# A change to a kernel

A Trainium2 kernel in raw Bass for eight cores. Each change is traced through the code before it is run; then its result is given, and at the end why.

## The inputs

From the reference program:

~~~python
D_MODEL = 1024
BATCH = 1
SEQ = 1024
DEPTH = 1
DN_HEADS = 8
DN_HEAD_DIM = 128
DN_WIDTH = DN_HEADS * DN_HEAD_DIM
CONV_K = 4
CHUNK = 64
S5_WIDTH = D_MODEL // 2
S5_GROUP = 16
S5_GROUPS = S5_WIDTH // S5_GROUP
S5_STATE = 64
EPS = 1e-6
IN_COLS = 4 * DN_WIDTH + 2 * DN_HEADS + 2 * S5_WIDTH + 2 * D_MODEL
kernel_name = 'hybrid_deltanet_s5_adaln_block'
_drawn_inputs = setup_inputs
def setup_inputs(seed: int = 0) -> dict:
    key = jax.random.key(seed)
    ks = jax.random.split(key, 24)
    nrm = jax.random.normal
    L_, D_ = DEPTH, D_MODEL
    dt_dn = jnp.exp(jax.random.uniform(ks[4], (L_, DN_HEADS), minval=np.log(1e-3), maxval=np.log(1e-1)))
    lam_re = -0.5 + 0.01 * nrm(ks[8], (L_, S5_GROUPS, S5_STATE))
    lam_im = jnp.broadcast_to(np.pi * jnp.arange(S5_STATE, dtype=jnp.float32), (L_, S5_GROUPS, S5_STATE))
    return {
        'x': nrm(ks[0], (BATCH, SEQ, D_)),
        'c': nrm(ks[1], (BATCH, D_)),
        'w_ada': nrm(ks[2], (L_, D_, 3 * D_)) * (0.5 * D_ ** -0.5),
        'b_ada': 0.01 * nrm(ks[3], (L_, 3 * D_)),
        'w_in': nrm(ks[5], (L_, D_, IN_COLS)) * D_ ** -0.5,
        'dn_conv_w': nrm(ks[6], (L_, CONV_K, 3 * DN_WIDTH)) * CONV_K ** -0.5,
        'dn_a_log': jnp.log(jax.random.uniform(ks[7], (L_, DN_HEADS), minval=1.0, maxval=16.0)),
        'dn_dt_bias': dt_dn + jnp.log(-jnp.expm1(-dt_dn)),
        'dn_norm_w': 1.0 + 0.02 * nrm(ks[9], (L_, DN_HEAD_DIM)),
        'w_proj_a': nrm(ks[10], (L_, DN_WIDTH, D_)) * DN_WIDTH ** -0.5,
        's5_lambda_re': lam_re,
        's5_lambda_im': lam_im,
        's5_log_dt': jax.random.uniform(ks[11], (L_, S5_GROUPS), minval=np.log(1e-3), maxval=np.log(1e-1)),
        's5_b_re': nrm(ks[12], (L_, S5_GROUPS, S5_STATE, S5_GROUP)) * (2 * S5_GROUP) ** -0.5,
        's5_b_im': nrm(ks[13], (L_, S5_GROUPS, S5_STATE, S5_GROUP)) * (2 * S5_GROUP) ** -0.5,
        's5_c_re': nrm(ks[14], (L_, S5_GROUPS, S5_GROUP, S5_STATE)) * S5_STATE ** -0.5,
        's5_c_im': nrm(ks[15], (L_, S5_GROUPS, S5_GROUP, S5_STATE)) * S5_STATE ** -0.5,
        's5_d': nrm(ks[16], (L_, S5_WIDTH)),
        's5_glu_w': nrm(ks[17], (L_, S5_WIDTH, S5_WIDTH)) * S5_WIDTH ** -0.5,
        's5_glu_b': 0.01 * nrm(ks[18], (L_, S5_WIDTH)),
        'w_proj_b': nrm(ks[19], (L_, S5_WIDTH, D_)) * S5_WIDTH ** -0.5,
        'w_out': nrm(ks[20], (L_, D_, D_)) * D_ ** -0.5,
        'final_norm_w': 1.0 + 0.02 * nrm(ks[21], (D_,)),
    }
def setup_inputs(seed=0):
    import zlib
    import numpy as np
    out = dict(_drawn_inputs(seed))
    spreads = {}
    factors = {'b_ada': 8.0,
     'dn_norm_w': 22.071,
     's5_lambda_re': 64.0,
     's5_lambda_im': 43.816,
     's5_log_dt': 54.088,
     's5_b_re': 54.088,
     's5_b_im': 62.424,
     's5_c_re': 54.032,
     's5_c_im': 60.472,
     's5_glu_b': 64.0,
     'final_norm_w': 7.864,
     's5_glu_w': 3.725}
    for name, (base, spread) in spreads.items():
        noise = np.random.default_rng([zlib.crc32(name.encode()), seed]).standard_normal(out[name].shape)
        drawn = base * np.exp(spread * noise) if base else spread * noise
        out[name] = __import__('jax').numpy.asarray(drawn.astype(out[name].dtype))
    for name, factor in factors.items():
        out[name] = (out[name] * factor).astype(out[name].dtype)
    return out
~~~

## The kernel

This version passes the check below. Parts that the changes do not touch are left out, as marked.

~~~python
from contextlib import ExitStack
import concourse.bass as bass
from concourse import mybir
CORES = 8
P = 128
D = 1024
T = 1024
OWN = T // CORES
HEADS, HD = 8, 128
KT = D // P
NT = T // P
HALF = T // 2
CONV_K = 4
QW = OWN + CONV_K
S5W, GROUPS, GI, PS = 512, 32, 16, 64
CT = S5W // P
CG = P // GI
STEP = 8
NCH = T // STEP
OC = OWN // STEP
NB = NT - 1
EPS = 1e-6
CW = 512
SUB = 16
# ... lines 25 to 34 left out
TILE_U, TILE_ZB, TILE_GLU, TILE_PB = 0, 4, 8, 10
# ... lines 36 to 54 left out
RX, RA = 3, 2
# ... lines 56 to 62 left out
SPLIT = [n for n in range(TILE_U, TILE_ZB)] + sorted(tile_of_head(t, s) for t in range(HEADS) for s in "qkv")
# ... lines 64 to 68 left out
def build_program(nc, a, out, y_dram, g_dram):
    ctx = ExitStack()
    with ctx:
# ... lines 72 to 74 left out
            return ctx.enter_context(nc.semaphore(name))
        sb = sb_in(ctx)
        cst = sb("cst", [P, NCONST, P])
        raw = sb("raw", [P, RW, D])
# ... lines 79 to 84 stand in the diff
        ident = cst[:, IDENT, :]
        w_landed = [sem(f"w_landed{n}") for n in range(RL)]
        w_hi, w_lo, w_lo_dve, w_used = sem("w_hi"), sem("w_lo"), sem("w_lo_dve"), sem("w_used")
# ... lines 88 to 99 left out
        def wait_read(eng, t):
            if t in SPLIT:
                wait_lo(eng, t)
            else:
                eng.wait_ge(w_used, t + 1)
# ... lines 105 to 114 left out
        def split_hi(act, t):
            wait_landed(act, t)
            n = SPLIT.index(t)
            if n >= RS:
                act.wait_ge(w_used, SPLIT[n - RS] + 1)
            act.activation(w_parts(t)[0], raw_of(t), ACT.Copy).then_inc(w_hi, 1)
        def split_lo(eng, t):
            eng.wait_ge(w_hi, SPLIT.index(t) + 1)
            hi, lo = w_parts(t)
            ins = eng.tensor_tensor(lo, raw_of(t), hi.bitcast(F32), ALU.subtract)
            ins.then_inc(w_lo_dve if t in LO_ON_DVE else w_lo, 1)
# ... lines 126 to 143 left out
        LR, LI, DTT, TH, LDT, NN, SN, SH, CC, MAG, T_A, T_B, DEN = range(13)
        Q = lambda n: q[:, n, :]
        s5_in, par, par_act, bb_done = sem("s5_in"), sem("par"), sem("par_act"), sem("bb_done")
# ... lines 147 to 151 left out
        def s5_sines(act):
            act.wait_ge(par, PAR_ANGLE)
            act.activation(Q(MAG), Q(LDT), ACT.Exp).then_inc(par_act, 1)
            act.activation(Q(SN), Q(TH), ACT.Sin).then_inc(par_act, 1)
            act.activation(Q(SH), Q(TH), ACT.Sin, scale=0.5).then_inc(par_act, 1)
        def s5_magnitudes(act):
            for k in range(OC):
                act.activation(mgk[:, k, :], Q(LDT), ACT.Exp, scale=float(STEP * k)).then_inc(par_act, 1)
            for k in range(NB):
                act.activation(mgk2[:, k, :], Q(LDT), ACT.Exp, scale=float(OWN * k)).then_inc(par_act, 1)
        def s5_params_pool(pool, bscr):
# ... lines 163 to 169 left out
            def link(ins):
                n[0] += 1
                ins.then_inc(bb_done, 1)
                pool.wait_ge(bb_done, n[0])
# ... lines 174 to 182 left out
        def s5_links(dve, n):
            def link(ins):
                n[0] += 1
                ins.then_inc(par, 1)
# ... lines 187 to 205 left out
        def s5_factor(dve, link, n, are, aim):
            tt = dve.tensor_tensor
            dve.wait_ge(par_act, 4)
            link(tt(Q(T_A), Q(SH), Q(SH), ALU.mult))
            link(dve.tensor_scalar(Q(CC), Q(T_A), -2.0, 1.0, ALU.mult, ALU.add))
            link(tt(are[:, 1, :], Q(MAG), Q(CC), ALU.mult))
            link(tt(aim[:, 1, :], Q(MAG), Q(SN), ALU.mult))
            link(dve.memset(are[:, 0, :], 1.0))
            link(dve.memset(aim[:, 0, :], 0.0))
            link(tt(Q(T_A), Q(LR), Q(LR), ALU.mult))
            link(tt(Q(T_B), Q(LI), Q(LI), ALU.mult))
            link(tt(Q(DEN), Q(T_A), Q(T_B), ALU.add))
            link(dve.reciprocal(Q(DEN), Q(DEN)))
            link(dve.tensor_scalar(Q(NN), are[:, 1, :], 1.0, None, ALU.subtract))
            link(tt(Q(T_A), Q(NN), Q(LR), ALU.mult))
            link(tt(Q(T_B), aim[:, 1, :], Q(LI), ALU.mult))
            link(tt(Q(T_A), Q(T_A), Q(T_B), ALU.add))
            link(tt(Q(T_A), Q(T_A), Q(DEN), ALU.mult))
            link(tt(Q(T_B), aim[:, 1, :], Q(LR), ALU.mult))
            link(tt(Q(TH), Q(NN), Q(LI), ALU.mult))
# ... lines 226 to 238 stand in the diff
                bi = aim[:, m:m + 1, :].to_broadcast([P, m, GROUPS])
                x0, x1 = pw[:, 0, 0:m, :], pw[:, 1, 0:m, :]
                link(tt(x0, sr, br, ALU.mult))
                link(tt(x1, si, bi, ALU.mult))
                link(tt(are[:, m + 1:2 * m + 1, :], x0, x1, ALU.subtract))
                link(tt(x0, sr, bi, ALU.mult))
                link(tt(x1, si, br, ALU.mult))
                link(tt(aim[:, m + 1:2 * m + 1, :], x0, x1, ALU.add))
            lo_, hi_ = slice(0, PS), slice(PS, P)
            for dst, rows, src, sgn in ((ua, lo_, are, 1.0), (ua, hi_, aim, 1.0), (va, lo_, aim, -1.0), (va, hi_, are, 1.0),
                                        (ca, lo_, are, 1.0), (ca, hi_, aim, -1.0), (cb, lo_, aim, -1.0), (cb, hi_, are, -1.0)):
                m = dst.shape[1]
                link(dve.tensor_scalar(dst[rows, :, :], src[rows, 0:m, :], sgn, None, ALU.mult))
# ... lines 252 to 258 stand in the diff
            bada = s1("bada", [P, 2 * KT])
            modT = s1("modT", [P, 2 * KT])
            mask = s1("mask", [P, NT])
            ss = s1("ss", [P, NT])
            rstd = s1("rstd", [P, NT])
            mhalf = s1("mhalf", [P, 1])
            x_in = [sem(f"x_in{n}") for n in range(RX)]
# ... lines 266 to 270 left out
            x_t, xT_done = sem("x_t"), sem("xT_done")
# ... lines 272 to 274 left out
            def h_lo(eng, k):
                eng.wait_ge(hH_done, k + 1)
                ins = eng.tensor_tensor(hL[:, k, :], xT[:, k, :], hH[:, k, :].bitcast(F32), ALU.subtract)
                ins.then_inc(hL_pool if k in HL_POOL else hL_dve, 1)
            p1 = s1("p1", [P, GROUPS, STEP + 1, GI])
# ... lines 280 to 282 left out
            tab2 = s1("tab2", [P, 2, GROUPS, STEP])
            dta = s1("dta", [P, 3, HEADS])
            baH = s1("baH", [P, KT, 2 * HEADS], F32R)
            baL = s1("baL", [P, KT, 2 * HEADS], F32R)
            xT_place = xT[:, :, :].rearrange("p k t -> p (k t)")
            un = xT_place[:, 0:P * GROUPS].rearrange("p (g j i) -> p g j i", j=STEP, i=GI)
# ... lines 289 to 297 stand in the diff
            bscr = early[:, 2 * P * STEP:3 * P * STEP].rearrange("p (a g i) -> p a g i", a=2, i=GI)
            rot = q[:, 0:4, :]
            dtb, alog, ea = (dta[:, n, :] for n in range(3))
            ct2, st2 = (tab2[:, n, :, :] for n in range(2))
            PcPs = tab2[:, :, :, :].rearrange("p a g c -> p (a g c)")[:, 0:2 * GROUPS * NB].rearrange("p (a g b) -> p a g b", a=2, b=NB)
            baW = mg0[:, :, :].rearrange("p g c -> p (g c)")[:, 0:KT * 2 * HEADS].rearrange("p (k c) -> p k c", k=KT)
            spots = areR[:, :, :].rearrange("p g c -> p (g c)")
# ... lines 305 to 308 left out
            dg = un[:, :, :, :].rearrange("p g j i -> p g (j i)")
            XO = mgk[:, :, :].rearrange("p k g -> p (k g)")[:, 0:GROUPS * (OC - 1)].rearrange("p (g c) -> p g c", g=GROUPS)
            yo = [t[0:OC, :, :, :].rearrange("c a g i -> c (a g i)").rearrange("c (j g i) -> c j g i", j=STEP, g=CG) for t in (s5b, s5c)]
            flat = lambda t: t.rearrange("p g c -> p (g c)")
            half2 = lambda t: (flat(t[:, :, :])[:, n * 512:(n + 1) * 512].rearrange("p (g c) -> p g c", g=GROUPS) for n in range(2))
# ... lines 314 to 320 stand in the diff
            names = ("s5tab", "s5_rev", "un_done", "ug_full", "ug_done", "w_ready", "wT_full", "w1_done", "X_full",
                     "own_done", "pre_done", "J_full", "state", "p_done", "K_full", "ksb_done", "ksb_d", "dg_zero", "y_full",
                     "yo_done", "ba_in", "baH_done", "baL_done", "ba_full", "ba_copied", "J_copied", "ba_t", "ba_nat", "col_act", "col_dve", "col_pe")
            (s5tab, s5_rev, un_done, ug_full, ug_done, w_ready, wT_full, w1_done, X_full, own_done, pre_done, J_full, state,
             p_done, K_full, ksb_done, ksb_d, dg_zero, y_full, yo_done, ba_in, baH_done, baL_done, ba_full, ba_copied, J_copied, ba_t, ba_nat,
# ... lines 326 to 332 left out
            v4 = lambda t: t[:, :, :].rearrange("p g (k i) -> p g k i", i=GI)
            wt2 = s5c[:, :, :, :].rearrange("p a g i -> p (a g i)").rearrange("p (g c) -> p g c", g=CG)
            Bb = lambda c, i: s5b[:, c, g8(i), :].unsqueeze(2).to_broadcast([P, CG, STEP, GI])
            Av = lambda t, i: t[:, :, g8(i)].rearrange("p k g -> p g k").unsqueeze(3).to_broadcast([P, CG, STEP, GI])
# ... lines 337 to 343 stand in the diff
                step(eng.tensor_tensor(p1[:, g8(i), :, :], C(0, STEP + 1), A(ca, STEP + 1), ALU.mult))
                step(eng.tensor_tensor(pt, C(1, STEP), A(cb, STEP), ALU.mult))
                eng.tensor_tensor(p1[:, g8(i), 0:STEP, :], p1[:, g8(i), 0:STEP, :], pt, ALU.add)
                step(eng.tensor_tensor(s5c[:, 1, g8(i), :], s5c[:, 1, g8(i), :], cb[:, STEP, g8(i)].unsqueeze(2).to_broadcast([P, CG, GI]), ALU.mult))
                step(eng.tensor_tensor(p1[:, g8(i), STEP, :], p1[:, g8(i), STEP, :], s5c[:, 1, g8(i), :], ALU.add))
            with nc.Block() as block:
                @block.sync
                def _(sp):
# ... lines 352 to 358 left out
                    for n in range(2):
                        sp.dma_start(xr[:, n, :], a["x"][n]).then_inc(x_in[n], 16)
                    sp.dma_start(cst[:, :, :], a["cst"]).then_inc(k_in, 16)
                    sp.dma_start(xr[:, 2, :], a["x"][2]).then_inc(x_in[2], 16)
# ... lines 363 to 366 left out
                        load_ada(f)
                    sp.dma_start(mask[:, :], a["mask"]).then_inc(mask_in, 16)
                    for f in range(2, 4):
# ... lines 370 to 376 stand in the diff
                    for t in range(RW, TILE_LATE):
                        load_w(sp, t)
                    for i in range(CT):
# ... lines 380 to 382 left out
                        for jr in range(STEP):
                            sp.dma_start(dg[jr * GI:(jr + 1) * GI, g8(i), (STEP - 1 - jr) * GI:P],
                                         taps_at[i % NK][0:GI, :, 0:(jr + 1) * GI]).then_inc(dg_in[i % NK], 16)
                    for n in range(NK):
                        sp.wait_ge(dg_in[n], 16 * STEP * CT // NK)
                    load_w(sp, TILE_LATE)
                    for i in range(CT):
                        sp.wait_ge(yo_done, 2 * i + 2)
                        sp.dma_start(y_dram.rearrange("(c j) x -> c j x", j=STEP)[:, :, i * P:(i + 1) * P],
                                     yo[i % NY].rearrange("c j g i -> c j (g i)")).then_inc(y_stored[i % NY], 16)
                    for n in range(NY):
                        sp.wait_ge(y_stored[n], 16 * CT // NY)
                    sp.wait_ge(g_stored, 16)
                @block.scalar
                def _(act):
                    act.dma_start(cT[:, :], a["cT"]).then_inc(small_in, 16)
                    act.dma_start(bada[:, :], a["bada"]).then_inc(small_in, 16)
                    def evict_x(n):
                        act.wait_ge(x_t, n + 1)
                        if n + RX < NT:
                            act.dma_start(xr[:, n % RX, :], a["x"][n + RX]).then_inc(x_in[n % RX], 16)
                        act.activation(xT[:, :, n * P:(n + 1) * P], ps[:, 2 * (n % 2):2 * (n % 2) + 2, :].rearrange("p a (k t) -> p (a k) t", k=4),
                                       ACT.Copy).then_inc(xT_done, 1)
                    for n in range(NT):
                        act.wait_ge(x_in[n % RX], 16 * (n // RX + 1))
                        if n:
                            act.wait_ge(sq_done, n)
                        act.activation(ps[:, 6:8, :].rearrange("p a b -> p (a b)"), xr[:, n % RX, :], ACT.Square, accum_out=ss[:, n:n + 1]).then_inc(sq_done, 1)
                        if n >= 1:
# ... lines 412 to 419 stand in the diff
                        act.wait_ge(mod_done, 5 * (half + 1))
                        for k in range(k0, k0 + KT // 2 + 1):
                            if k < k0 + KT // 2:
# ... lines 423 to 426 left out
                    act.wait_ge(xT_done, NT)
                    scaled_and_split(0)
                    split_hi(act, 0)
# ... lines 430 to 444 stand in the diff
                        act.wait_ge(wT_full, i + 1)
                        if i >= 1:
                            act.wait_ge(X_full, i)
                        for n in range(2):
# ... lines 449 to 455 stand in the diff
                            act.activation(taps_at[i % NK][0:GI, 4 * n:4 * n + 4, :], ps[0:GI, 6 + n, :].rearrange("p (g c) -> p g c", g=4), ACT.Copy).then_inc(ksb_done, 1)
                    act.wait_ge(ba_full, 1)
                    act.activation(baT, ps[0:2 * HEADS, 4:6, :].rearrange("p a b -> p (a b)"), ACT.Copy).then_inc(ba_copied, 1)
                    act.wait_ge(J_full, 1)
                    act.activation(rr[:, :, 1:OC], ps[:, 1, 0:GROUPS * (OC - 1)].rearrange("p (g c) -> p g c", g=GROUPS), ACT.Copy).then_inc(J_copied, 1)
# ... lines 461 to 466 left out
                    for i in range(CT):
# ... lines 468 to 470 left out
                        for n in range(2):
                            act.activation(yo[i % NY][:, :, 4 * n:4 * n + 4, :].rearrange("c j g i -> c g j i"),
                                           ps[0:OC, 4 + 2 * (i % 2) + n, :].rearrange("c (g j i) -> c g j i", g=4, j=STEP), ACT.Copy).then_inc(yo_done, 1)
# ... lines 474 to 480 left out
                def _(pool):
# ... lines 482 to 494 left out
                    def step(ins):
                        m[0] += 1
                        ins.then_inc(p_done, 1)
                        pool.wait_ge(p_done, m[0])
                    pool.wait_ge(par, PAR_DONE)
# ... lines 500 to 506 stand in the diff
                    pool.memset(mg0[:, :, 0:1], 0.0).then_inc(s5_rev, 1)
                    pool.wait_ge(par_act, PAR_ACT)
                    pool.tensor_copy(mg0[:, :, 1:OC], mgk[:, 1, :].unsqueeze(2).to_broadcast([P, GROUPS, OC - 1])).then_inc(s5_rev, 1)
                    pool.wait_ge(ug_full, 8)
                    pool.memset(dg[:, :, :], 0.0).then_inc(dg_zero, 1)
                    for i in range(1, CT):
                        if i == 1:
                            pool.wait_ge(s5tab, NDVE)
# ... lines 515 to 521 stand in the diff
                    pool.wait_ge(wT_full, CT)
                    pool.tensor_tensor(d1[:, :, 1:OC], XO, ct[:, :, 1:OC], ALU.mult).then_inc(s5_rev, 1)
                    pool.wait_ge(J_copied, 1)
                    pool.tensor_tensor(rr[:, :, 1:OC], rr[:, :, 1:OC], st_[:, :, 1:OC], ALU.mult).then_inc(s5_rev, 1)
                    pool.wait_ge(s5_rev, 4)
                    pool.tensor_tensor(d1[:, :, 1:OC], d1[:, :, 1:OC], rr[:, :, 1:OC], ALU.add).then_inc(s5_rev, 1)
                @block.tensor
                def _(pe):
                    def transpose_x(n):
# ... lines 531 to 533 left out
                        for k in range(KT):
                            tr = pe.transpose(ps[:, 2 * (n % 2) + k // 4, k % 4 * P:(k % 4 + 1) * P], xr[:, n % RX, k * P:(k + 1) * P], ident)
                        tr.then_inc(x_t, 1)
# ... lines 537 to 557 left out
                    for t in range(TILE_U, TILE_ZB):
                        wait_lo(pe, t)
                        for kk in range(2):
                            k = 2 * (t - TILE_U) + kk
                            pe.wait_ge(hL_pool if k in HL_POOL else hL_dve, len([n for n in range(k + 1) if (n in HL_POOL) == (k in HL_POOL)]))
                            for jr in range(STEP):
                                mm = product3(pe, ps[:, jr, :], hH[:, k, STEP - 1 - jr::STEP], hL[:, k, STEP - 1 - jr::STEP],
                                              *(w[:, kk * CW:(kk + 1) * CW] for w in w_parts(t)), k == 0, k == KT - 1)
                        mm.then_inc(w_used, 1)
                    pe.wait_ge(un_done, STEP)
                    for b in range(8):
                        for n in range(4):
                            tr = pe.transpose(ps[:, b, n * P:(n + 1) * P], un[:, 4 * b + n, :, :].rearrange("p j i -> p (j i)"), ident)
                        tr.then_inc(ug_full, 1)
# ... lines 572 to 591 stand in the diff
                            mm = pe.matmul(ps[0:GI, 6 + n // 4, n % 4 * P:(n % 4 + 1) * P], bbst[:, gr, :],
                                           p1[:, gr, 0:STEP, :].rearrange("p k i -> p (k i)"), start=True, stop=True)
                        mm.then_inc(K_full, 1)
                    def chunk_states(i):
# ... lines 596 to 598 left out
                        for n in range(CG):
                            mm = pe.matmul(ps[:, 2 + n // 4, n % 4 * P:(n % 4 + 1) * P], w1[:, n, :], ug[:, i * CG + n, :], start=True, stop=True)
                        mm.then_inc(X_full, 1)
                    def decay_and_beta(i):
                        if i == 0:
                            pe.wait_ge(baL_done, 1)
                        for k in range(i * KT // CT, (i + 1) * KT // CT):
# ... lines 606 to 615 left out
                    pe.wait_ge(own_done, CT)
                    pe.matmul(ps[:, 1, 0:GROUPS * (OC - 1)], cst[:, JSWAP, :], flat(XO), start=True, stop=True).then_inc(J_full, 1)
                    pe.wait_ge(pre_done, 4 * CT)
# ... lines 619 to 636 left out
                    for n in range(NK):
                        pe.wait_ge(dg_in[n], 16 * STEP * CT // NK)
                    pe.wait_ge(ksb_done, 2 * CT)
# ... lines 640 to 642 left out
                    pe.matmul(ps[:, 3, :], cst[:, JSWAP, :], flat(t2), start=True, stop=True).then_inc(J_full, 1)
# ... lines 644 to 656 left out
                def _(dve):
                    def normalise(n):
                        dve.wait_ge(sq_done, n + 1)
                        dve.tensor_scalar(ss[:, n:n + 1], ss[:, n:n + 1], 1.0 / D, EPS, ALU.mult, ALU.add).then_inc(ms_done, 1)
                        dve.wait_ge(rstd_done, n + 2)
                        dve.tensor_scalar(xr[:, n % RX, :], xr[:, n % RX, :], rstd[:, n:n + 1], None, ALU.mult).then_inc(xn_done, 1)
                    def column_block(f):
                        m, half = ADA[f]
                        dve.wait_ge(ada_used, 2 * f + 2)
                        dve.tensor_tensor(pick[:, :, :], ps[:, 4 + f % 2, :].rearrange("p (q d) -> p q d", q=4),
                                          cst[:, IDENT:IDENT + 1, :].to_broadcast([P, 4, P]), ALU.mult).then_inc(ada_out, 1)
# ... lines 668 to 673 left out
                    dve.tensor_copy(cB[:, :, :], cT[:, :].unsqueeze(2).to_broadcast([P, KT, P])).then_inc(cB_done, 1)
                    def one_plus_scale(half, n):
                        dve.wait_ge(mod_done, n - 1)
                        sc = modT[:, KT + 4 * half:KT + 4 * half + 4]
# ... lines 678 to 696 stand in the diff
                        xk = xT[:, k, :].rearrange("p (n t) -> p n t", n=NT)
                        dve.scalar_tensor_tensor(xk, mask[:, :].unsqueeze(2).to_broadcast([P, NT, P]), modT[:, k:k + 1], xk, ALU.mult, ALU.add).then_inc(hf_done, 1)
                    for k in range(KT // 2):
                        shifted(k)
                        if k:
# ... lines 702 to 707 stand in the diff
                        shifted(k)
# ... lines 709 to 745 stand in the diff
                        tt(v4(dgw), Bb(0, i), Av(ua, i), ALU.mult).then_inc(w_ready, 1)
                        if i == 0:
                            tt(v4(tmp), Bb(1, i), Av(va, i), ALU.mult).then_inc(w_ready, 1)
                            dve.wait_ge(w_ready, 2)
                            tt(v4(dgw), v4(dgw), v4(tmp), ALU.add).then_inc(w_ready, 1)
                            dve.wait_ge(w_ready, 3)
                    def taps(i):
                        if i >= 1:
                            dve.wait_ge(ksb_d, i)
# ... lines 755 to 768 stand in the diff
                            m[0] += 1
                            tt(dst[:, :, OC - 1 - k], src[:, :, k], mgk[:, k, :], ALU.mult).then_inc(s5tab, 1)
                    for k in range(NB):
                        for dst, src in ((are2R, ct2), (aim2R, st2)):
# ... lines 773 to 778 stand in the diff
                            powers(i + 1)
                        taps(i)
                        dve.wait_ge(X_full, i + 1)
                        X = ps[:, 2:4, :].rearrange("p a (g c) -> p (a g) c", g=4)
                        dve.tensor_copy(XO[:, g8(i), :], X[:, :, NCH - OC:NCH - 1]).then_inc(own_done, 1)
                        Xb = X[:, :, 0:NB * OC].rearrange("p g (b c) -> p g b c", c=OC)
                        for n, power in enumerate((areR, aimR)):
                            tt(pr, Xb, power[:, g8(i), :].unsqueeze(2).to_broadcast([P, CG, NB, OC]), ALU.mult).then_inc(pre_done, 1)
# ... lines 787 to 790 left out
                    def state_step(ins):
                        n_state[0] += 1
                        ins.then_inc(state, 1)
# ... lines 794 to 813 left out
                    dve.tensor_tensor(z, ba[:, :, HEADS:2 * HEADS].rearrange("p n h -> p h n"),
                                      dtb.unsqueeze(2).to_broadcast([P, HEADS, NT]), ALU.add).then_inc(ba_nat, 1)
# ... lines 816 to 820 left out
                    dve.scalar_tensor_tensor(g, az, -1.0,
                                             ea.unsqueeze(2).to_broadcast([P, HEADS, NT]), ALU.mult, ALU.mult).then_inc(col_dve, 1)
# ... lines 823 to 836 left out
        with ExitStack() as c4:
# ... lines 838 to 856 left out
            with nc.Block() as block:
# ... lines 858 to 868 left out
                def _(pe):
# ... lines 870 to 880 left out
                    for t in range(TILE_ZB, TILE_GLU):
# ... lines 882 to 885 left out
                        mm.then_inc(w_used, 1)
# ... lines 887 to 891 left out
                    for t in range(TILE_GLU, TILE_PB):
# ... lines 893 to 896 left out
                        mm.then_inc(w_used, 1)
# ... lines 898 to 904 left out
                    for t in range(TILE_PB, TILE_DN):
# ... lines 906 to 909 left out
                        mm.then_inc(w_used, 1)
                @block.scalar
                def _(act):
# ... lines 913 to 918 left out
                    act.wait_ge(w_used, TILE_GLU)
# ... lines 920 to 928 left out
                    act.wait_ge(w_used, TILE_DN)
# ... lines 930 to 934 left out
                def _(dve):
                    dve.tensor_tensor(hO[:, :, :], hH[:, :, T - OWN:T].bitcast(F32), hL[:, :, T - OWN:T].bitcast(F32), ALU.add).then_inc(own_ready, 1)
                    dve.wait_ge(gate_in, 48)
                    dve.tensor_copy(cB[:, :, :], cT[:, :].unsqueeze(2).to_broadcast([P, KT, P])).then_inc(cB4_done, 1)
# ... lines 939 to 947 left out
                    dve.wait_ge(w_used, TILE_PB)
# ... lines 949 to 967 left out
        with ExitStack() as c5:
# ... lines 969 to 978 left out
            Y = [s5(f"Y{n}", [P, NT, P]) for n in range(2)]
# ... lines 980 to 993 left out
            flat = lambda t: t[:, :, :].rearrange("p n d -> p (n d)")
# ... lines 995 to 1017 left out
            AB, LB, SB, CB = 2, 4, 6, 7
# ... lines 1019 to 1057 left out
            def own_unit(pe, block_no, u):
# ... lines 1059 to 1064 left out
                if u % 2 == 1:
                    mm.then_inc(w_used, 1)
            def head_unit(pe, t, u):
# ... lines 1068 to 1079 left out
                if k == KT - 1:
                    if s != "q" and half == 0:
                        mm.then_inc(S["half_full"], 1)
                    else:
                        mm.then_inc(w_used, 1)
            def projection_unit(pe, i):
# ... lines 1086 to 1095 left out
                if n:
                    mm.then_inc(w_used, 1)
# ... lines 1098 to 1106 left out
            with nc.Block() as block:
                @block.sync
                def _(sp):
                    sp.dma_start(cw[:, :, :], a["conv"]).then_inc(S["cw_in"], 16)
                    sp.dma_start(eye16[:, :], a["eye16"]).then_inc(S["cw_in"], 16)
                    def load_decay(h):
# ... lines 1113 to 1115 left out
                        sp.dma_start(flat(rg[h % 2]), g_dram[h * NT:(h + 1) * NT, :].rearrange("n t -> (n t)").unsqueeze(0).to_broadcast([P, T])).then_inc(S["rg_in"][h % 2], 16)
# ... lines 1117 to 1272 left out
                def _(act):
                    def evict(h, s, half):
# ... lines 1275 to 1277 left out
                        else:
                            act.wait_ge(w_used, tile_of_head(h, s) + 1)
# ... lines 1280 to 1335 left out
                    def own(block_no):
                        name = OWN_BLOCKS[block_no]
                        act.wait_ge(w_used, tile_of_own(block_no) + OWN_TILES)
# ... lines 1339 to 1500 left out
                def _(dve):
# ... lines 1502 to 1535 left out
                    def system(h, g):
# ... lines 1537 to 1541 left out
                        for n in range(GT):
                            c = GT * g + n
                            ins = dve.scalar_tensor_tensor(N_[:, c, :], rg[h % 2][:, c, :], csc[:, h % 2, C3, c:c + 1], ps[:, AB + g, n * P:(n + 1) * P],
                                                           ALU.mult, ALU.mult)
                        ins.then_inc(a_free[g], 1)
# ... lines 1547 to 1556 left out
                    def blocks_inverse(h):
                        dve.wait_ge(S["n16_done"], 5 * (h + 1))
                        dve.tensor_copy(X16[:, :, :], eye16[:, :].unsqueeze(1).to_broadcast([P, NT, SUB])).then_inc(S["sub_done"], 1)
                    def substitution(h, i):
# ... lines 1561 to 1564 left out
                        tt(row16(w), row16(w), N16[:, :, i:w].to_broadcast([P, NT, w]), ALU.mult).then_inc(S["sub_done"], 1)
# ... lines 1566 to 1584 left out
                    def second_x(h):
                        for g in range(NQ):
                            dve.wait_ge(y_done[g], (NL - 1) * h + 1)
                            for k in range(2):
                                ins = dve.transpose(diag32(X, g, k, 32 * k), diag32(Y[h % 2], g, 2 * k, 64 * k))
                            ins.then_inc(x_done[g], 1)
                    def level_y(h, l):
                        for g in range(NQ):
                            dve.wait_ge(y_lev[g], (NL - 1) * h + l)
                            Yh, new = Y[h % 2], lev_y(g)
                            if l == 1:
                                yv = quad(Yh, g).rearrange("p n (q two b) -> p (n q) two b", two=2, b=SUB)[:, :, 1, :]
                                ins = tt(yv, yv, new.rearrange("p n (q b) -> p (n q) b", b=SUB), ALU.add)
                            elif l == 2:
                                for k in range(2):
                                    ins = dve.tensor_copy(diag32(Yh, g, 2 * k, 64 * k + 32), new[32 * k:32 * k + 32, :, 32 * k:32 * k + 32])
                            else:
                                ins = dve.tensor_copy(quad(Yh, g)[0:PS, :, PS:P], new[0:PS])
                            ins.then_inc(y_done[g], 1)
# ... lines 1604 to 1623 left out
                    def done_heads(s):
# ... lines 1625 to 1635 left out
                        elif s in (4, 5):
                            dve.wait_ge(S["ro_done"], 1)
                            dve.wait_ge(S["on_done"], 2)
                            for k in range(GT * (s - 4), min(GT * (s - 3), heads)):
                                ins = dve.scalar_tensor_tensor(Oall[:, k, :], Oall[:, k, :], ro[:, k:k + 1], zraw[:, k * HD:(k + 1) * HD],
                                                               ALU.mult, ALU.mult)
                            ins.then_inc(S["on_done"], 1)
# ... lines 1643 to 1718 left out
        with ExitStack() as c7:
# ... lines 1720 to 1743 left out
            with nc.Block() as block:
# ... lines 1745 to 1752 left out
                def _(pe):
# ... lines 1754 to 1760 left out
                    mm.then_inc(w_used, 1)
# ... lines 1762 to 1767 left out
                    for t in range(TILE_OUT, NTILES):
# ... lines 1769 to 1774 left out
                        mm.then_inc(w_used, 1)
# ... lines 1776 to 1796 left out
                def _(dve):
# ... lines 1798 to 1802 left out
                    dve.scalar_tensor_tensor(yb[:, :], gtan[:, D:2 * D], 1.0, yb[:, :], ALU.add, ALU.mult).then_inc(Z["mb7_done"], 1)
                    wait_z(dve, "ro_done", 2)
                    dve.scalar_tensor_tensor(Oall[:, LH, :], Oall[:, LH, :], ro[:, LH:], zraw[:, LH * HD:], ALU.mult, ALU.mult).then_inc(Z["on_done"], 1)
                    dve.wait_ge(w_used, TILE_OUT)
# ... lines 1807 to 1812 left out
                    dve.wait_ge(w_used, NTILES)
# ... lines 1814 to 1819 left out
                    dve.tensor_scalar(ss7[:, :], ss7[:, :], 1.0 / D, EPS, ALU.mult, ALU.add).then_inc(Z["res_dve"], 1)
# ... lines 1821 to 1877 left out
    for core in range(CORES):
# ... lines 1879 to 1898 left out
~~~

## The check

Each version is built for the chip and then run in the instruction-level simulator with its race detector on. The run must end, and the outputs must be finite and agree with the reference within bounds. A version can fail by a data race, a semaphore race, a deadlock, NaN or inf, wrong values, a read of memory that it has not written, or a refusal by the build. The simulator fills memory that was never written with NaN and refuses most reads of bytes that still belong to an earlier tile.

## Change 1, to the kernel above

~~~diff
--- before.py
+++ after.py
@@ -79,6 +79,7 @@
         wH = sb("wH", [P, RS, D], F32R)
         wL = sb("wL", [P, RS, D], F32R)
         cols = sb("cols", [P, HEADS, NCOL, NT])
+        h_at = nc.sbuf_base
         hH = sb("hH", [P, KT, T], F32R)
         hL = sb("hL", [P, KT, T], F32R)
         ps = ctx.enter_context(nc.psum_tensor("ps", [P, 8, 512], F32))
@@ -226,13 +227,15 @@
             link(tt(Q(T_B), Q(T_B), Q(TH), ALU.subtract))
             link(tt(Q(T_B), Q(T_B), Q(DEN), ALU.mult))
             assert n[0] == PAR_FACTOR
-        def s5_powers(dve, link, n, are, aim, pw):
+        def s5_rotations(dve, link):
             tt = dve.tensor_tensor
             for _r in range(3):
                 link(tt(Q(DEN), Q(CC), Q(CC), ALU.mult))
                 link(tt(Q(NN), Q(SN), Q(SN), ALU.mult))
                 link(dve.scalar_tensor_tensor(Q(SN), Q(CC), 2.0, Q(SN), ALU.mult, ALU.mult))
                 link(tt(Q(CC), Q(DEN), Q(NN), ALU.subtract))
+        def s5_powers(dve, link, n, are, aim, pw):
+            tt = dve.tensor_tensor
             for m in (1, 2, 4):
                 sr, si = are[:, 1:m + 1, :], aim[:, 1:m + 1, :]
                 br = are[:, m:m + 1, :].to_broadcast([P, m, GROUPS])
@@ -252,7 +255,8 @@
             assert n[0] == PAR_DONE, n[0]
         with ExitStack() as c1:
             s1 = sb_in(c1)
-            xr = s1("xr", [P, RX, D])
+            xr = nc.alloc_sbuf_tensor_at("xr", [P, RX, D], F32, offset=h_at + KT // 2 * T * 4)
+            tables = s1("tables", [P, 3 * D])
             xT = s1("xT", [P, KT, T])
             wada = s1("wada", [P, RA, KT // 2, CW])
             cT = s1("cT", [P, KT])
@@ -289,9 +293,8 @@
             ug = xT_place[:, P * GROUPS:(P + NCH) * GROUPS].rearrange("p (g c) -> p g c", g=GROUPS)
             ada_place = wada[:, :, :, :].rearrange("p r k c -> p (r k c)")
             dgw, tmp, w1, ksb = (ada_place[:, n * CG * P:(n + 1) * CG * P].rearrange("p (g c) -> p g c", g=CG) for n in range(4))
-            xr_place = xr[:, :, :].rearrange("p n d -> p (n d)")
-            ct, st_, areR, aimR, mg0 = (xr_place[:, n * GROUPS * OC:(n + 1) * GROUPS * OC].rearrange("p (g c) -> p g c", g=GROUPS) for n in range(5))
-            are2R, aim2R = (xr_place[:, 5 * GROUPS * OC + n * GROUPS * NB:5 * GROUPS * OC + (n + 1) * GROUPS * NB].rearrange("p (g c) -> p g c", g=GROUPS)
+            ct, st_, areR, aimR, mg0 = (tables[:, n * GROUPS * OC:(n + 1) * GROUPS * OC].rearrange("p (g c) -> p g c", g=GROUPS) for n in range(5))
+            are2R, aim2R = (tables[:, 5 * GROUPS * OC + n * GROUPS * NB:5 * GROUPS * OC + (n + 1) * GROUPS * NB].rearrange("p (g c) -> p g c", g=GROUPS)
                             for n in range(2))
             are, aim = (early[:, n * (STEP + 1) * GROUPS:(n + 1) * (STEP + 1) * GROUPS].rearrange("p (k g) -> p k g", g=GROUPS) for n in range(2))
             pw = early[:, 2 * (STEP + 1) * GROUPS:(2 * (STEP + 1) + 8) * GROUPS].rearrange("p (a k g) -> p a k g", a=2, g=GROUPS)
@@ -314,7 +317,7 @@
             (d1, rr), (t1, t2), (SS, bb) = half2(dgw), half2(tmp), half2(w1)
             b1, b2 = bb[:, :, 0:NB], bb[:, :, NB:2 * NB]
             pr = flat(tmp[:, :, :])[:, 0:CG * NB * OC].rearrange("p (g b c) -> p g b c", g=CG, b=NB)
-            tab4 = [flat(tmp[:, :, :])[:, n * 512:n * 512 + GROUPS * STEP].rearrange("p (g c) -> p g c", g=GROUPS) for n in range(2)]
+            tab4 = [flat(t[:, :, :])[:, 0:GROUPS * STEP].rearrange("p (g c) -> p g c", g=GROUPS) for t in (areR, aimR)]
             baT = s5c[0:2 * HEADS, :, :, :].rearrange("p a g i -> p (a g i)")
             NY = 2
             COL_AFTER = 2
@@ -337,7 +340,8 @@
             skip = q[0:GI, NN:NN + CG * GI // GROUPS, :].rearrange("p a g -> p (a g)").rearrange("p (g i) -> p g i", g=CG)
             NTAB = 68
             PSTEPS = 4
-            NDVE = NTAB + PSTEPS
+            OUT_POOL = CT // 2
+            NDVE = NTAB + 2 * OC + 2 * NB + PSTEPS * (CT - OUT_POOL)
             def output_powers(eng, i, step, pt):
                 C = lambda c, n: s5c[:, c, g8(i), :].unsqueeze(2).to_broadcast([P, CG, n, GI])
                 A = lambda t, n: t[:, 0:n, g8(i)].rearrange("p k g -> p g k").unsqueeze(3).to_broadcast([P, CG, n, GI])
@@ -370,7 +374,6 @@
                         load_ada(f)
                     for t in range(RW):
                         load_w(sp, t)
-                    sp.wait_ge(x_t, NT)
                     sp.dma_start(baW, a["wba"]).then_inc(ba_in, 16)
                     sp.dma_start(dtb, a["dtb"]).then_inc(ba_in, 16)
                     sp.dma_start(alog, a["alog"]).then_inc(ba_in, 16)
@@ -412,8 +415,9 @@
                             evict_x(n - 1)
                         if n == 2:
                             s5_step_size(act)
-                        if n == 3:
                             s5_sines(act)
+                        if n == 5:
+                            s5_magnitudes(act)
                     evict_x(NT - 1)
                     def scaled_and_split(half):
                         k0 = half * KT // 2
@@ -430,15 +434,14 @@
                     split_hi(act, 1)
                     scaled_and_split(1)
                     split_hi(act, 2)
-                    s5_magnitudes(act)
                     split_hi(act, 3)
                     act.wait_ge(ba_in, 48)
                     act.activation(baH[:, :, :], baW, ACT.Copy).then_inc(baH_done, 1)
                     act.activation(ea, alog, ACT.Exp).then_inc(col_act, 1)
                     act.wait_ge(w_used, TILE_ZB)
-                    for jr in range(STEP):
+                    for jr in range(0, STEP, 2):
                         act.activation(un[:, :, jr, :], ps[:, jr, :].rearrange("p (g i) -> p g i", i=GI), ACT.Copy).then_inc(un_done, 1)
-                    for b in range(8):
+                    for b in range(0, 8, 2):
                         act.wait_ge(ug_full, b + 1)
                         act.activation(ug[:, 4 * b:4 * b + 4, :], ps[:, b, :].rearrange("p (g c) -> p g c", g=4), ACT.Copy).then_inc(ug_done, 1)
                     for i in range(CT):
@@ -449,7 +452,7 @@
                             act.activation(w1[:, 4 * n:4 * n + 4, :], ps[:, n, :].rearrange("p (g s) -> p g s", g=4), ACT.Copy).then_inc(w1_done, 1)
                         act.wait_ge(K_full, i + 1)
                         if i == 0:
-                            act.wait_ge(p_done, PSTEPS * (CT - 1))
+                            act.wait_ge(p_done, PSTEPS * OUT_POOL)
                         if i >= NK:
                             act.wait_ge(dg_in[i % NK], 16 * STEP * (i // NK))
                         for n in range(2):
@@ -500,7 +503,6 @@
                     pt = ksb[:, :, :].rearrange("p g (k i) -> p g k i", i=GI)
                     output_powers(pool, 0, step, pt)
                     output_powers(pool, 1, step, pt)
-                    output_powers(pool, 2, step, pt)
                     pool.wait_ge(baH_done, 1)
                     pool.tensor_tensor(baL[:, :, :], baW, baH[:, :, :].bitcast(F32), ALU.subtract).then_inc(baL_done, 1)
                     pool.wait_ge(baL_done, 1)
@@ -515,7 +517,7 @@
                         else:
                             pool.wait_ge(w_ready, 2 * i + 1)
                         pool.tensor_tensor(v4(wt2), Bb(1, i), Av(va, i), ALU.mult).then_inc(p_done, 1)
-                        pool.wait_ge(p_done, PSTEPS * (CT - 1) + i)
+                        pool.wait_ge(p_done, PSTEPS * OUT_POOL + i)
                         pool.wait_ge(w_ready, 2 * i + 2)
                         pool.tensor_tensor(v4(dgw), v4(dgw), v4(wt2), ALU.add).then_inc(w_ready, 1)
                     pool.wait_ge(own_done, CT)
@@ -572,20 +574,18 @@
                     def weights(i):
                         pe.wait_ge(w_ready, 2 * i + 3)
                         if i == 0:
-                            pe.wait_ge(ug_done, 2)
+                            pe.wait_ge(ug_done, 8)
                         else:
                             pe.wait_ge(w1_done, 2 * i)
                         for n in range(CG):
                             tr = pe.transpose(ps[:, n // 4, n % 4 * P:(n % 4 + 1) * P], dgw[:, n, :], ident)
                         tr.then_inc(wT_full, 1)
                     def kernel_taps(i):
-                        if i < CT - 1:
+                        if i < OUT_POOL:
                             pe.wait_ge(p_done, PSTEPS * (i + 1))
                         else:
                             pe.wait_ge(s5tab, NDVE)
-                        if i == 0:
-                            pe.wait_ge(ug_done, 8)
-                        else:
+                        if i:
                             pe.wait_ge(ksb_done, 2 * i)
                         for n in range(CG):
                             gr = i * CG + n
@@ -678,19 +678,54 @@
                         dve.tensor_scalar(sc, sc, 1.0, None, ALU.add).then_inc(mod_done, 1)
                     n_par = [0]
                     link = s5_links(dve, n_par)
+                    tt = dve.tensor_tensor
+                    m = [0]
+                    def step(ins):
+                        m[0] += 1
+                        ins.then_inc(s5tab, 1)
+                        dve.wait_ge(s5tab, m[0])
+                    def rotate():
+                        step(tt(rot[:, 2, :], rot[:, 0, :], rot[:, 0, :], ALU.mult))
+                        step(tt(rot[:, 3, :], rot[:, 1, :], rot[:, 1, :], ALU.mult))
+                        step(dve.scalar_tensor_tensor(rot[:, 1, :], rot[:, 0, :], 2.0, rot[:, 1, :], ALU.mult, ALU.mult))
+                        step(tt(rot[:, 0, :], rot[:, 2, :], rot[:, 3, :], ALU.subtract))
+                    def table_start(c_, s_):
+                        step(dve.memset(c_[:, :, 0:1], 1.0))
+                        step(dve.memset(s_[:, :, 0:1], 0.0))
+                        step(dve.tensor_copy(c_[:, :, 1:2], rot[:, 0, :].unsqueeze(2)))
+                        step(dve.tensor_copy(s_[:, :, 1:2], rot[:, 1, :].unsqueeze(2)))
+                        rotate()
+                    def table_double(c_, s_, k):
+                        cr = rot[:, 0, :].unsqueeze(2).to_broadcast([P, GROUPS, k])
+                        sr = rot[:, 1, :].unsqueeze(2).to_broadcast([P, GROUPS, k])
+                        x0, x1 = tab4[0][:, :, 0:k], tab4[1][:, :, 0:k]
+                        step(tt(x0, c_[:, :, 0:k], cr, ALU.mult))
+                        step(tt(x1, s_[:, :, 0:k], sr, ALU.mult))
+                        step(tt(c_[:, :, k:2 * k], x0, x1, ALU.subtract))
+                        step(tt(x0, c_[:, :, 0:k], sr, ALU.mult))
+                        step(tt(x1, s_[:, :, 0:k], cr, ALU.mult))
+                        step(tt(s_[:, :, k:2 * k], x0, x1, ALU.add))
+                        rotate()
                     for n in range(3):
                         normalise(n)
                     s5_angle(dve, link, n_par)
+                    s5_factor(dve, link, n_par, are, aim)
                     dve.wait_ge(k_in, 16)
-                    for n in range(3, 5):
-                        normalise(n)
+                    normalise(3)
+                    s5_rotations(dve, link)
+                    normalise(4)
                     column_block(0)
-                    for n in range(5, 7):
-                        normalise(n)
-                    s5_factor(dve, link, n_par, are, aim)
+                    normalise(5)
+                    s5_powers(dve, link, n_par, are, aim, pw)
+                    normalise(6)
+                    step(dve.tensor_copy(rot[:, 0, :], Q(CC)))
+                    step(dve.tensor_copy(rot[:, 1, :], Q(SN)))
+                    table_start(ct, st_)
+                    table_double(ct, st_, 2)
                     column_block(1)
                     one_plus_scale(0, 5)
                     normalise(7)
+                    table_double(ct, st_, 4)
                     dve.wait_ge(mask_in, 16)
                     def shifted(k):
                         dve.wait_ge(hs_done, k + 1)
@@ -702,6 +737,7 @@
                             h_lo(dve, k - 1)
                     h_lo(dve, KT // 2 - 1)
                     column_block(2)
+                    table_double(ct, st_, 8)
                     column_block(3)
                     one_plus_scale(1, 10)
                     for k in range(KT // 2, KT):
@@ -709,37 +745,6 @@
                         if k - 1 >= KT // 2 and k - 1 not in HL_POOL:
                             h_lo(dve, k - 1)
                     h_lo(dve, KT - 1)
-                    tt = dve.tensor_tensor
-                    m = [0]
-                    def step(ins):
-                        m[0] += 1
-                        ins.then_inc(s5tab, 1)
-                        dve.wait_ge(s5tab, m[0])
-                    def rotate():
-                        step(tt(rot[:, 2, :], rot[:, 0, :], rot[:, 0, :], ALU.mult))
-                        step(tt(rot[:, 3, :], rot[:, 1, :], rot[:, 1, :], ALU.mult))
-                        step(dve.scalar_tensor_tensor(rot[:, 1, :], rot[:, 0, :], 2.0, rot[:, 1, :], ALU.mult, ALU.mult))
-                        step(tt(rot[:, 0, :], rot[:, 2, :], rot[:, 3, :], ALU.subtract))
-                    def table(c_, s_, n):
-                        step(dve.memset(c_[:, :, 0:1], 1.0))
-                        step(dve.memset(s_[:, :, 0:1], 0.0))
-                        step(dve.tensor_copy(c_[:, :, 1:2], rot[:, 0, :].unsqueeze(2)))
-                        step(dve.tensor_copy(s_[:, :, 1:2], rot[:, 1, :].unsqueeze(2)))
-                        k = 2
-                        while k < n:
-                            rotate()
-                            cr = rot[:, 0, :].unsqueeze(2).to_broadcast([P, GROUPS, k])
-                            sr = rot[:, 1, :].unsqueeze(2).to_broadcast([P, GROUPS, k])
-                            x0, x1 = tab4[0][:, :, 0:k], tab4[1][:, :, 0:k]
-                            step(tt(x0, c_[:, :, 0:k], cr, ALU.mult))
-                            step(tt(x1, s_[:, :, 0:k], sr, ALU.mult))
-                            step(tt(c_[:, :, k:2 * k], x0, x1, ALU.subtract))
-                            step(tt(x0, c_[:, :, 0:k], sr, ALU.mult))
-                            step(tt(x1, s_[:, :, 0:k], cr, ALU.mult))
-                            step(tt(s_[:, :, k:2 * k], x0, x1, ALU.add))
-                            k *= 2
-                        rotate()
-                    s5_powers(dve, link, n_par, are, aim, pw)
                     def powers(i):
                         if i >= 1:
                             dve.wait_ge(wT_full, i)
@@ -755,14 +760,9 @@
                         step(tt(skip, cst[0:GI, IDENT:IDENT + 1, 0:GI].to_broadcast([GI, CG, GI]), s5d[:, g8(i)].unsqueeze(2).to_broadcast([GI, CG, GI]), ALU.mult))
                         dve.wait_ge(ksb_done, 2 * i + 2)
                         tt(taps_at[i % NK][0:GI, :, 0:GI], taps_at[i % NK][0:GI, :, 0:GI], skip, ALU.add).then_inc(ksb_d, 1)
-                    step(dve.tensor_copy(rot[:, 0, :], Q(CC)))
-                    step(dve.tensor_copy(rot[:, 1, :], Q(SN)))
-                    output_powers(dve, CT - 1, step, v4(tmp))
-                    dve.wait_ge(bb_done, 9)
-                    powers(0)
-                    table(ct, st_, OC)
-                    table(ct2, st2, STEP)
-                    assert m[0] == NDVE, m[0]
+                    table_start(ct2, st2)
+                    table_double(ct2, st2, 2)
+                    table_double(ct2, st2, 4)
                     dve.wait_ge(par_act, PAR_ACT)
                     for k in range(OC):
                         for dst, src in ((areR, ct), (aimR, st_)):
@@ -773,6 +773,17 @@
                             m[0] += 1
                             tt(dst[:, :, NB - 1 - k], src[:, :, k], mgk2[:, k, :], ALU.mult).then_inc(s5tab, 1)
                     dve.wait_ge(s5tab, m[0])
+                    dve.wait_ge(bb_done, 9)
+                    for i in range(OUT_POOL, CT):
+                        output_powers(dve, i, step, v4(tmp))
+                    assert m[0] == NDVE, m[0]
+                    powers(0)
+                    dve.wait_ge(w_used, TILE_ZB)
+                    for jr in range(1, STEP, 2):
+                        dve.tensor_copy(un[:, :, jr, :], ps[:, jr, :].rearrange("p (g i) -> p g i", i=GI)).then_inc(un_done, 1)
+                    for b in range(1, 8, 2):
+                        dve.wait_ge(ug_full, b + 1)
+                        dve.tensor_copy(ug[:, 4 * b:4 * b + 4, :], ps[:, b, :].rearrange("p (g c) -> p g c", g=4)).then_inc(ug_done, 1)
                     dve.wait_ge(s5_rev, 2)
                     for i in range(CT):
                         if i + 1 < CT:
~~~

### Trace

1. Hunks in order.
- `h_at = nc.sbuf_base` records the base before `hH`.
- `s5_rotations` (writes DEN, NN, SN, CC) is split from `s5_powers`.
- `xr` moves to `h_at + KT // 2 * T * 4`. A new `tables` [P, 3072] holds `ct, st_, areR, aimR, mg0, are2R, aim2R`.
- `tab4` moves from `tmp` to `areR`/`aimR`.
- `OUT_POOL = 2`, and `NDVE` is recounted.
- SP drops `wait_ge(x_t, NT)` before the `baW` load.
- ACT runs `s5_sines` at n == 2 and `s5_magnitudes` at n == 5. It evicts even banks to `un` and `ug`, and waits `p_done` 8.
- Pool does `output_powers` for 0 and 1 only, with its `p_done` base at 8.
- PE `weights(0)` waits `ug_done` 8, and `kernel_taps` splits at `OUT_POOL`.
- DVE runs factor, rotations, powers and the cosine table among the normalisations. It then builds the rest, `output_powers` 2 and 3, and the odd evictions.

2. Space and `xr`. The new `tables` is 3 * 1024 * 4 = 12288 bytes, the same as the old `xr`, so the total does not grow. Its last view ends at 5 * 512 + 2 * 224 = 3008, inside 3072. `xr` starts 16384 bytes into `hH`, which is `hH[:, 4]`, and its three rows cover k = 4, 5, 6.

3. Can ACT write `hH[:, 4..6]` while `xr` is live? `evict_x(7)` starts with `act.wait_ge(x_t, 8)`. The last transpose needs the last `xn_done`, hence `normalise(7)`, which waited `sq_done` 8. The DMA refills n = 3..7 were waited on through `x_in`. `scaled_and_split(0)` has k0 = 0 and handles `hH` 0..3; `scaled_and_split(1)` follows. All `xr` reads and writes therefore precede the first `hH[:, 4]` write.

4. `baW` without the `x_t` wait. `mg0` is in `tables`, which no x DMA touches now. The next writer is the Pool memset of `mg0[:, :, 0:1]`, after `pool.wait_ge(baL_done, 1)`. `dtb` and `alog` are in `dta`. The removed wait protected only the old alias.

5. ACT order at n == 2. `s5_sines` waits `par` PAR_ANGLE. DVE reaches `s5_angle` after `normalise(2)`, which needs `sq_done` 3, and square 2 was issued earlier in the same trip. `s5_step_size` precedes the sines on ACT. `s5_factor` waits `par_act` 4, which is one step-size increment plus the three of `s5_sines`. DVE then waits `sq_done` 4 for `normalise(3)`, and ACT gives it in trip 3. No cycle.

6. Magnitudes at n == 5 read `Q(LDT)`, index 4. `rot` is `q[:, 0:4, :]`, so LR, LI, DTT and TH only. The sines read TH, and DVE overwrites TH only after `par_act` 4. Rotations write DEN, NN, SN and CC, none read by the magnitudes. The Pool parameter lines that read `q` are left out; the factors end in T_A and T_B, which rotations and tables leave alone.

7. Is `early` live under something written between factor and powers? Its allocation is left out. The earlier version also wrote `are[:, 1]` before the h stages and read it after them, so `early` cannot lie under h data. `pw` ends at 26 * 32 = 832 and `bscr` starts at 2048, so powers and Pool's scratch are disjoint.

8. `s5tab` count. Two copies; cosine table: start 4 + rotate 4, then doublings at k = 2, 4, 8, each 6 + 4, giving 38. Second table: 8 + 20 = 28. Sum 68 = NTAB. The reversal loops add 2 * 16 + 2 * 7 = 46. `output_powers` has four `step` calls, for two indices: 8. Total 122, and NDVE = 68 + 32 + 14 + 8 = 122, so the assert holds. Only DVE increments it in the printed lines.

9. `tab4` in `areR`/`aimR`: each view is 256 columns of 512, with k at most 8. Its last use is `table_double(ct2, st2, 4)`, and the reversal into `areR` follows the waiting `step`. `spots` is also `areR`, its users left out; this region is fully rewritten in both versions, so early contents could not survive there.

10. PAR_DONE now arrives before `column_block(1)`. Pool then writes `pt = ksb`, which is `ada_place[3072:4096]`, the second half of `wada` slot 1. Is PE still reading w_ada tiles there? DVE's own scratch `tmp` comes after `column_block(3)`, so it is safe. For Pool, the lines before `pool.wait_ge(par, PAR_DONE)` are left out. The guard `k - 1 >= KT // 2 and k - 1 not in HL_POOL` shows Pool owns some second-half `h_lo`. Such an `h_lo` waits `hH_done` of at least 5, which follows `mod_done` 10, hence `column_block(3)` and every w_ada product. If those subtractions stand before the PAR_DONE wait, `ksb` is free. No printed line places them after it, so the race is possible but not shown.

11. `output_powers(dve, 2)`. If `p1` shares bytes with `early`, group 16 starts at 16 * 144 = 2304, inside `bscr`'s 2048..3072. DVE now waits `bb_done` 9 first. Pool's groups 0..15 end at 2304 and Pool is past its own scratch links. `s5c` slices are disjoint by g8; Pool's whole-`s5c` `wt2` write waits `s5tab` NDVE at i == 1.

12. `p_done`. Pool gives 4 * 2 = 8. `kernel_taps(0)` and `(1)` wait 4 and 8; 2 and 3 wait `s5tab` 122. The `wt2` waits are 8 + 1, 8 + 2, 8 + 3. ACT's first tap write waits 8, after the last `pt` use. Consistent.

13. Split evictions. ACT takes jr = 0, 2, 4, 6 and DVE 1, 3, 5, 7, both after `w_used` 4. Each makes four `un_done` increments, and PE waits for the total of 8. `un` overlays xT blocks 0..3; their `h_lo` reads precede the products through the PE waits on `hL`. For `ug`, PE fills bank b, then `ug_full` reaches b + 1. The readers use banks of different parity, and PE is at a later bank. PSUM reads by both engines meet the Trainium skill's PSUM rule that two engines must not access one bank and quadrant at the same time.

14. Could partial `ug_done` counts mislead? The old wait for 2 would be ambiguous with two producers. `weights(0)` now waits 8, the full total, before writing banks 0 and 1. The order of `weights(0)` and `kernel_taps(0)` on PE is left out, but ACT waits `wT_full` before `K_full` in each trip. Pool's `dg` memset waits `ug_full` 8.

15. Deadlock test for DVE. Before `wait_ge(w_used, 4)` come `bb_done` 9, its own steps and `powers(0)`, which waits only its own `w_ready`. PE's products need `hL`, already issued by DVE. Pool's output powers need PAR_DONE, given early. No cycle closes.

16. Weighing. Counts, aliases and bank hand-overs agree in every printed place. The riskiest access is Pool's `ksb` scratch against `wada` slot 1. What covers it is Pool's own `h_lo` wait `eng.wait_ge(hH_done, k + 1)`, provided it precedes the scratch, as the PE's need for those `hL` blocks suggests. The forecast is a pass, with a data race there as the main alternative.

Verdict before the run: it passes the check (chance of passing: 77 in 100).

### Result

The version passed the check. It also gave the right result on a Trainium2 chip.

## Why change 1 passed

A near version failed with a data race:

~~~text
RaceCondition: Single-core race (core 0)
WRITE(p1) without proper synchronization with prior op READ(p1) which is Pool instruction #21, but this WRITE is only synchronized with Pool instructions through #14.
Prior Instruction I-362 :  PL TensorCopy wait:S[bb_done]>=6 out=[dt.float32@s5b_set:[[1024, 128], [1, 512]]] in=[dt.float32@p1_set+2048:[[4608, 128], [1, 512]]]  update:S[bb_done]++1
Current Instruction I-1466 : DVE TensorTensor wait:S[s5tab]>=114 out=[dt.float32@p1_set+2304:[[4608, 128], [1, 1152]]] in=[dt.float32@s5c_set+256:[[1024, 128], [16, 8], [0, 9], [1, 16]], dt.float32@ca_set+16:[[288, 128], [1, 8], [32, 9], [0, 16]]] op=AluOpType.mult  update:S[s5tab]++1
~~~

From that version to this one:

~~~diff
--- before.py
+++ after.py
@@ -774,8 +774,8 @@
                             tt(dst[:, :, NB - 1 - k], src[:, :, k], mgk2[:, k, :], ALU.mult).then_inc(s5tab, 1)
                     dve.wait_ge(s5tab, m[0])
+                    dve.wait_ge(bb_done, 9)
                     for i in range(OUT_POOL, CT):
                         output_powers(dve, i, step, v4(tmp))
                     assert m[0] == NDVE, m[0]
-                    dve.wait_ge(bb_done, 9)
                     powers(0)
                     dve.wait_ge(w_used, TILE_ZB)
~~~

The change splits `output_powers` between Pool (indices 0 and 1) and DVE (indices 2 and 3), so DVE now writes group 16 of `p1`. The message shows where that write lands: I-1466 writes `p1_set+2304`, 1152 columns, which is group 16 onward (16 * 144 = 2304). Pool's parameter scratch is in the same tensor: I-362 reads `p1_set+2048`, 512 columns, that is 2048 to 2560. The two overlap at 2304 to 2560.

The scratch is `bscr`, cut from `early` at `2 * P * STEP` = 2048. Pool's own later writes to `p1` follow its `link` waits, but DVE needs a semaphore.

In the near version `dve.wait_ge(bb_done, 9)` stood after the `output_powers` loop. The DVE write was ordered with Pool only through instruction #14, while the reader was #21 and ran with `wait:S[bb_done]>=6`. In this version the wait comes before the loop, so that read, which itself increments `bb_done`, is complete before DVE writes `p1`. In the kernel before the change DVE computed only index 3, whose write starts at 24 * 144 = 3456, beyond the scratch. The wait after `output_powers` was enough there. The deciding rule comes from the message: a write to `p1` must be ordered after the other engine's read of the same bytes.

The trace in hindsight. The forecast was right. Step 11 decided it: it computed group 16 at 2304 inside 2048..3072 and named `bb_done` 9 as the guard. It left the overlay as an "if", because the definition of `early` is left out; the message's offsets confirm it. Step 16 nevertheless ranked "Pool's `ksb` scratch against `wada` slot 1" as the riskiest access. That doubt from step 10 rested on left-out Pool lines, and the pass shows no race there in the simulator. Step 13 met the PSUM rule by parity of banks, and the chip run gave the right result. Step 7 also rested on the left-out allocation of `early`. Steps 6 and 14 lean on left-out parameter and PE lines. Step 15 is incomplete: before `w_used` DVE also waits `par_act` PAR_ACT, which ACT gives from trip 5 on, and some `hL` blocks come from Pool, not DVE; neither closes a cycle in the run.

To carry over. When work moves to another engine with a wider index range, recompute the bytes its first new write touches and check that the wait on the other engine's scratch reads stands before that write, not merely before a later one.
